# A change to a kernel

A Trainium2 kernel in Tile. Each change is traced through the code before it is run; then its result is given, and at the end why.

## The inputs

From the reference program:

~~~python
D_MODEL = 1024
BATCH = 1
SEQ = 256
DEPTH = 2
N_A_LAYERS = DEPTH // 2
N_B_LAYERS = DEPTH - N_A_LAYERS
N_DENSE_FFN = (DEPTH + 1) // 2
N_MOE_FFN = DEPTH // 2
D_RNN = D_MODEL
RNN_BLOCKS = 8
RNN_BLOCK_W = D_RNN // RNN_BLOCKS
CONV_W = 4
LRU_C = 8.0
MEM_TOKENS = 256
MEM_HEADS = 4
MEM_HEAD_DIM = D_MODEL // 8
MEM_W = MEM_HEADS * MEM_HEAD_DIM
DIFF_HEADS = 8
DIFF_HEAD_DIM = D_MODEL // 16
DIFF_V_DIM = 2 * DIFF_HEAD_DIM
DIFF_QK_W = DIFF_HEADS * 2 * DIFF_HEAD_DIM
DIFF_V_W = DIFF_HEADS * DIFF_V_DIM
Q_BLOCK = 128
FFN_DIM = (7 * D_MODEL) // 2
N_EXPERTS = 8
TOP_K = 2
EXPERT_DIM = FFN_DIM
MOE_BLOCK = 256
LN_EPS = 1e-5
DEEPNORM_ALPHA = (2.0 * DEPTH) ** 0.25
DEEPNORM_BETA = (8.0 * DEPTH) ** -0.25
kernel_name = "yoco_rglru_diffattn_moe_deepnorm"
~~~

The reference program's inputs, by name, type and shape:

~~~text
x: float32 [1, 256, 1024]
mem: float32 [1, 256, 1024]
a_w_in: float32 [1, 1024, 2560]
a_conv_w: float32 [1, 4, 1024]
a_conv_b: float32 [1, 1024]
a_w_rgate: float32 [1, 8, 128, 128]
a_b_rgate: float32 [1, 1024]
a_w_igate: float32 [1, 8, 128, 128]
a_b_igate: float32 [1, 1024]
a_lambda: float32 [1, 1024]
a_w_out: float32 [1, 1536, 1024]
w_kv_shared: float32 [1024, 2048]
b_w_q: float32 [1, 1024, 1536]
b_lambda: float32 [1, 4, 64]
b_subln_g: float32 [1, 128]
b_w_out: float32 [1, 1536, 1024]
mem_w_kv: float32 [2, 1024, 1024]
ffn_w13: float32 [1, 1024, 7168]
ffn_w2: float32 [1, 3584, 1024]
moe_router: float32 [1, 1024, 8]
moe_w13: float32 [1, 8, 1024, 7168]
moe_w2: float32 [1, 8, 3584, 1024]
ln_g: float32 [2, 2, 1024]
ln_b: float32 [2, 2, 1024]
~~~

## The kernel

This version passes the check below. Parts that the changes do not touch are left out, as marked.

~~~python
import math
from collections import deque
from contextlib import ExitStack
import concourse.bass as bass
import concourse.tile as tile
from concourse import mybir
from concourse.bass import ds
from concourse._compat import with_exitstack
F32 = mybir.dt.float32
F32R = mybir.dt.float32r
BF16 = mybir.dt.bfloat16
I32 = mybir.dt.int32
AF = mybir.ActivationFunctionType
OP = mybir.AluOpType
AX = mybir.AxisListType
ET = mybir.EngineType
T = 256
D = 1024
KT = D // 128
FFN = 3584
NE = 8
ALPHA = 4.0 ** 0.25
EPS = 1e-5
LAM_INIT = 0.8 - 0.6 * math.exp(-0.3)
BIG = 1.0e6
NJ = FFN // 512
N_RAW = 4
N_PARTS = 5
N_EARLY = 4
class Stream:
    def __init__(self, nc, free, room):
        self.nc, self.free, self.room = nc, deque(free), deque(room)
        self.todo, self.loaded, self.ready, self.hold = deque(), deque(), deque(), False
        self.known, self.half, self.pair = False, None, None
    def add(self, ap, a, b, cols=False, whole=False):
        self.todo.append((ap, a, b, cols, whole))
    def add_plain(self, dst, src):
        self.todo.append((src, dst, None, None, None))
    def load(self):
        while self.todo and (self.todo[0][2] is None or self.free):
            if callable(self.todo[0][0]) and not self.known:
                return
            ap, a, b, cols, whole = self.todo.popleft()
            if b is None:
                self.nc.sync.dma_start(a, ap)
                continue
            slot = self.free.popleft()
            pool, name, again = slot
            v = pool.tile([128, 2048], F32, name=name)[:, :a * b].rearrange("p (a b) -> p a b", a=a)
            self.nc.sync.dma_start(v, ap() if callable(ap) else ap)
            self.loaded.append(([v] if whole else self.halves(v, cols), cols, whole, slot))
    @staticmethod
    def halves(v, cols):
        a, b = v.shape[1:]
        if a == 1:
            return [v]
        return [v[:, :, h * b // 2:(h + 1) * b // 2] if cols else v[:, h * a // 2:(h + 1) * a // 2] for h in range(2)]
    def back(self, place):
        pool, name, again = place
        if again is self.room or again is True and type(name) is tuple:
            self.room.append((pool, name if type(name) is tuple else (name,), True))
        elif again:
            self.free.append(place)
    def uses(self, slots):
        return any(slot in slots for slot in list(self.free) + [l[3] for l in self.loaded] +
                   ([self.half[3]] if self.half else []))
    def tiles(self, place, n, m, parts):
        pool, names, _ = place
        if len(names) == 2:
            return [pool.tile([128, n, m], F32R, name=name) for name in names]
        t = pool.tile([128, 2048], F32R, name=names[0])[:, :parts * n * m]
        return t.rearrange("p (s a b) -> s p a b", s=parts, a=n)
    def split(self):
        nc = self.nc
        self.load()
        while self.room and not self.hold and (self.loaded or self.half):
            place = self.room.popleft()
            if self.half:
                hi, src, cols, slot, first, whole = self.half
                self.half = None
                lo = self.tiles(place, *src.shape[1:], 1)[0]
                nc.vector.tensor_sub(lo, src, hi.bitcast(F32))
                self.back(slot)
                pieces = list(zip(self.halves(hi, cols), self.halves(lo, cols)))
                pieces = [(*w, (first, place) if w is pieces[-1] else ()) for w in pieces]
                if whole == "pair" and not self.pair:
                    self.pair = pieces
                else:
                    if self.pair:
                        pieces = [w for two in zip(self.pair, pieces) for w in two]
                        self.pair = None
                    self.ready += pieces
            else:
                todo, cols, whole, slot = self.loaded[0]
                src = todo.pop(0)
                if not todo:
                    self.loaded.popleft()
                if whole:
                    hi = self.tiles(place, *src.shape[1:], 1)[0]
                    nc.scalar.activation(hi, src, AF.Copy)
                    self.half = hi, src, cols, slot, place, whole
                else:
                    if not todo:
                        self.back(slot)
                    hi, lo = self.tiles(place, *src.shape[1:], 2)
                    nc.scalar.activation(hi, src, AF.Copy)
                    nc.vector.tensor_sub(lo, src, hi.bitcast(F32))
                    self.ready.append((hi, lo, (place,)))
            self.load()
    def take(self, n):
        self.split()
        got = [self.ready.popleft() for _ in range(n)]
        for _, _, places in got:
            for place in places:
                self.back(place)
        return [g[:2] for g in got]
    def get(self):
        return self.take(1)[0]
@with_exitstack
def trunk(ctx, tc, x, mem, a_w_in, a_conv_w, a_conv_b, a_w_rgate, a_b_rgate, a_w_igate, a_b_igate,
# ... lines 121 to 123 left out
    PE, ACT, DVE, POOL, SP = nc.tensor, nc.scalar, nc.vector, nc.gpsimd, nc.sync
    const = ctx.enter_context(tc.tile_pool(name="const", bufs=1))
    rawp = ctx.enter_context(tc.tile_pool(name="raw", bufs=1))
    parts = ctx.enter_context(tc.tile_pool(name="parts", bufs=1))
    res = ctx.enter_context(tc.tile_pool(name="res", bufs=1))
    xr = ctx.enter_context(tc.tile_pool(name="xr", bufs=1))
    small = ctx.enter_context(tc.tile_pool(name="small", bufs=2))
    psum = ctx.enter_context(tc.tile_pool(name="psum", bufs=4, space=bass.MemoryType.PSUM))
    ctx.enter_context(tc.manual_schedule())
    def bank():
        return psum.tile([128, 512], F32, name="mm")
    turn_ = [0]
    def banks(which=None):
        turn_[0] ^= 1
        a = psum.tile([128, 1024], F32, name=f"acc{turn_[0] if which is None else which}", bufs=1)
        return [a[:, :512], a[:, 512:]]
    side, in_turn = deque(), [1]
    def tick(n=1):
        for _ in range(n):
            while side:
                g = side.popleft()
                try:
                    next(g)
                    side.append(g) if in_turn else side.appendleft(g)
                    break
                except StopIteration:
                    pass
    def drain(g=None):
        if g is None:
            while side:
                tick()
        else:
            for _ in g:
                pass
    def wslice(w, r0, nk, c0, nco):
        return w[r0:r0 + nk * 128, c0:c0 + nco].rearrange("(k p) f -> p k f", p=128)
    PLACE = {0: [(0, 0, 64)], 1: [(1, 0, 128), (1, 128, 8)], 5: [(5, 0, 64)], 6: [(6, 0, 64)], 7: [(7, 0, 64)]}
    for p in range(2, 5):
        PLACE[p] = [(p, 0, 128)]
    ids = {}
    def stages(p):
        for j in range(NJ + 1):
            if j < NJ:
                yield (p, "g", j)
                yield (p, "u", j)
            if j:
                yield (p, "w", j - 1)
    def chain(*places):
        out_ = []
        for p in places:
            s_ = list(stages(p))
            out_ = out_[:-1] + s_[:2] + out_[-1:] + s_[2:] if out_ else s_
        return out_
    def merge(a, b):
        out_, i = [], 0
        for n, x_ in enumerate(a):
            out_.append(x_)
            k = (n + 1) * len(b) // len(a)
            out_ += b[i:k]
            i = k
        return out_
    def join(a, b):
        return a[:-1] + b[:2] + a[-1:] + b[2:]
# ... lines 187 to 192 left out
    def expert_id(p):
        if p not in ids:
            ids[p] = nc.values_load(
                ord_i[0:1, p - 1:p], engines=[ET.SP], min_val=0, max_val=NE - 1,
                skip_runtime_bounds_check_because="one of the numbers 1 to 7, taken by a permutation")
        return ids[p]
    def stage_loads(seq, moving=()):
        def rows_(w, p, r0, nk, c0, n):
            if p == 0:
                return wslice(w[0, 0], r0, nk, c0, n)
            return lambda: w[0, ds(expert_id(p), 1), r0:r0 + nk * 128, c0:c0 + n].rearrange(
                "o (k p) f -> p (o k) f", p=128)
# ... lines 205 to 214 left out
    gl = res.tile([128, KT, T], F32, name="h0")
    x_t = res.tile([128, 2, D], F32, name="h1")
    for t in range(2):
        SP.dma_start(x_t[:, t], x[0, t * 128:(t + 1) * 128, :])
    def stream():
        return Stream(nc, [(rawp, f"raw{i}", True) for i in range(N_RAW)],
                      [(parts, (f"part{i}",), True) for i in range(N_PARTS)])
    st = stream()
    def add_w(w, c0, n):
        for i in range(n):
            st.add(wslice(w, 0, KT, c0 + i * 256, 256), 8, 256, True)
    def add_t(w, c0):
        for k in range(2):
            st.add(wslice(w, k * 512, 4, c0, 512), 4, 512)
    def add_rows(w, r0, n):
        for i in range(n):
            st.add(wslice(w, r0 + i * 256, 2, 0, D), 2, D)
# ... lines 232 to 234 left out
    st.late = len(st.todo)
# ... lines 236 to 259 left out
    jp = const.tile([128, 128], I32, name="jp")
    POOL.iota(jp, pattern=[[1, 128]], base=0, channel_multiplier=-1)
    rt = const.tile([128, KT, NE], F32, name="rt")
    POOL.dma_start(rt, moe_router[0].rearrange("(k p) e -> p k e", p=128))
    ident = const.tile([128, 128], F32, name="ident")
    DVE.tensor_scalar(ident, jp, 0.0, None, op0=OP.is_equal)
    before = const.tile([128, 128], BF16, name="before")
    DVE.tensor_scalar(before, jp, 0.0, None, op0=OP.is_gt)
    ones = const.tile([128, 128], BF16, name="ones")
    DVE.memset(ones, 1.0)
    slots = const.tile([128, 320], F32, name="slots")
    POOL.iota(slots, pattern=[[1, 320]], base=0, channel_multiplier=0, allow_small_or_imprecise_dtypes=True)
    b_rt = const.tile([128, NE], F32, name="b_rt")
    halves = const.tile([128, 8], F32, name="halves")
    DVE.memset(halves, -0.5)
    def keep_warm(n):
        p = bank().rearrange("p (a b) -> p a b", a=4)
        for _ in range(n):
            PE.matmul(p, lhsT=ones, rhs=ones[:, None].to_broadcast([128, 4, 128]), start=True, stop=True)
    def transpose_split(src, hi, lo, t):
        for h in range(2):
            p = bank().rearrange("p (k c) -> p k c", k=4)
            for k in range(4):
                PE.transpose(p[:, k], src[:, (4 * h + k) * 128:(4 * h + k + 1) * 128], ident)
            c = slice(t * 128, (t + 1) * 128)
            ACT.activation(hi[:, 4 * h:4 * h + 4, c], p, AF.Copy)
            DVE.tensor_sub(lo[:, 4 * h:4 * h + 4, c], p, hi[:, 4 * h:4 * h + 4, c].bitcast(F32))
    def feature_major(src, ts):
        for t in ts:
            if t is not None:
                transpose_split(src[:, t], x_hi, x_lo, t)
                st.hold = t == 0
            yield
    def mm3(o, l_hi, l_lo, r_hi, r_lo, start, stop):
        PE.matmul(o, lhsT=l_hi, rhs=r_hi, start=start, stop=False)
        PE.matmul(o, lhsT=l_hi, rhs=r_lo, start=False, stop=False)
        PE.matmul(o, lhsT=l_lo, rhs=r_hi, start=False, stop=stop)
    def w_piece(a_hi, a_lo):
        p = bank().rearrange("p (m c) -> p m c", m=2)
        for m in range(2):
            w_hi, w_lo = st.get()
            for k in range(KT):
                mm3(p[:, m], w_hi[:, k], w_lo[:, k], a_hi[:, k], a_lo[:, k], k == 0, k == KT - 1)
            if m == 0:
                tick()
        return p
    def t_pieces(a_hi, a_lo, per=1):
        p = [bank() for _ in range(2)]
        for h in range(4):
            w_hi, w_lo = st.get()
            for t in range(2):
                c = slice(t * 128, (t + 1) * 128)
                for k in range(2):
                    mm3(p[t], a_hi[:, 2 * h + k, c], a_lo[:, 2 * h + k, c], w_hi[:, k], w_lo[:, k],
                        h == 0 and k == 0, h == 3 and k == 1)
            if h < 3:
                tick(per)
        return p
    def rows_part(acc, w, l_hi, l_lo, kt, toks, first, last):
        w_hi, w_lo = w
        for t in toks:
            c = slice(t * 128, (t + 1) * 128)
            for h in range(2):
                f = slice(h * 512, (h + 1) * 512)
                mm3(acc[t][h], l_hi[:, kt, c], l_lo[:, kt, c], w_hi[:, 0, f], w_lo[:, 0, f], first, last)
    def load_gb(gb, layer, i):
        for s, v in enumerate((ln_g, ln_b)):
            row = v[layer, i:i + 1, :]
            POOL.dma_start(gb[:, s], row.to_broadcast([128, D]) if hasattr(row, "to_broadcast") else row)
        return gb
    def ln_head(r, gb):
        stats = small.tile([128, 2, 6], F32, name="stats")
        for h in range(2):
            DVE.bn_stats(stats[:, h], r[:, h * 512:(h + 1) * 512])
        mv = small.tile([128, 2], F32, name="mv")
        DVE.bn_aggr(mv, stats)
        var = small.tile([128, 1], F32, name="var")
        DVE.tensor_scalar(var, mv[:, 1:2], EPS, None, op0=OP.add)
        rstd = small.tile([128, 1], F32, name="rstd", bufs=3)
# ... lines 339 to 343 left out
    def ln_tail(r, rstd, gb, dst):
        for h in range(2):
            f = slice(h * 512, (h + 1) * 512)
            DVE.scalar_tensor_tensor(dst[:, f], r[:, f], rstd, gb[:, 1, f], op0=OP.mult, op1=OP.add)
    def ln_rows(r, gb, dst):
        ln_tail(r, ln_head(r, gb), gb, dst)
    def residual(r, acc_t, h_t):
        for h in range(2):
            f = slice(h * 512, (h + 1) * 512)
            DVE.scalar_tensor_tensor(r[:, f], h_t[:, f], ALPHA, acc_t[h], op0=OP.mult, op1=OP.add)
        return r
    pa = ExitStack()
    act = pa.enter_context(tc.tile_pool(name="act", bufs=1))
    x_hi = xr.tile([128, KT, T], F32R, name="x_hi")
    x_lo = xr.tile([128, KT, T], F32R, name="x_lo")
    vec = act.tile([128, 73], F32, name="vec")
    k1 = act.tile([128, 4, T], F32, name="k1")
    v1 = act.tile([128, 2, 512], F32, name="v1")
    def mem_attention(at, nb, turned, q, k, v, go, kept):
        p, sm = {}, {}
        pts = [a.rearrange("p (h m t) -> p h m t", h=2, m=2) for a in turned]
        mx, pair = {}, {}
        def scores(h0):
            pair[h0] = banks()
            mx[h0] = at.tile([128, 2, 2], F32, name="mx")
            for i in range(2):
                s = pair[h0][i].rearrange("p (t m) -> p t m", t=2)
                for t in range(2):
                    PE.matmul(s[:, t], lhsT=q[:, h0 + i, t * 128:(t + 1) * 128], rhs=k[:, h0 + i],
                              start=True, stop=True)
            for i in range(2):
                DVE.tensor_reduce(mx[h0][:, i], pair[h0][i].rearrange("p (t m) -> p t m", t=2), axis=AX.X, op=OP.max)
            DVE.tensor_scalar(mx[h0], mx[h0], -(128.0 ** -0.5), None, op0=OP.mult)
        def expo(h0):
            p[h0] = at.tile([128, D], F32, name="mem_t", bufs=nb).rearrange("p (i t m) -> p i t m", i=2, t=2)
            sm[h0] = at.tile([128, 2, 2], F32, name="sm")
            for i in range(2):
                for t in range(2):
                    ACT.activation(p[h0][:, i, t], pair[h0][i][:, t * T:(t + 1) * T], AF.Exp,
                                   bias=mx[h0][:, i, t:t + 1], scale=128.0 ** -0.5,
                                   accum_out=sm[h0][:, i, t:t + 1])
        def normalize(h0):
            DVE.reciprocal(sm[h0], sm[h0])
            for i in range(2):
                for t in range(2):
                    DVE.tensor_scalar(p[h0][:, i, t], p[h0][:, i, t], sm[h0][:, i, t:t + 1], None, op0=OP.mult)
        def turn(h0):
            pair[h0] = [bank(), bank()]
            for i in range(2):
                pt = pair[h0][i].rearrange("p (m t) -> p m t", m=2)
                for t in range(2):
                    for m in range(2):
                        PE.transpose(pt[:, m, t * 128:(t + 1) * 128], p[h0][:, i, t, m * 128:(m + 1) * 128], ident)
        def keep(h0):
            for i in range(2):
                ACT.activation(pts[h0 // 2][:, i], pair[h0][i].rearrange("p (m t) -> p m t", m=2), AF.Copy)
        def apply(h0):
            o = bank().rearrange("p (i t) -> p i t", i=2)
            for i in range(2):
                h = h0 + i
                for m in range(2):
                    PE.matmul(o[:, i], lhsT=v[:, m, h * 128:(h + 1) * 128], rhs=pts[h0 // 2][:, i, m],
                              start=m == 0, stop=m == 1)
            c = slice(8 + h0, 10 + h0)
            ACT.activation(cat_hi[:, c], o, AF.Copy)
            DVE.tensor_sub(cat_lo[:, c], o, cat_hi[:, c].bitcast(F32))
# ... lines 410 to 434 left out
    mp = memp.enter_context(tc.tile_pool(name="memp", bufs=1))
    mem_hi = mp.tile([128, KT, T], F32R, name="mem_hi")
    mem_lo = mp.tile([128, KT, T], F32R, name="mem_lo")
    catp = ExitStack()
    cp = catp.enter_context(tc.tile_pool(name="cat", bufs=1))
    cat_hi = cp.tile([128, 12, T], F32R, name="cat_hi")
    cat_lo = cp.tile([128, 12, T], F32R, name="cat_lo")
    l0 = ExitStack()
    lp = l0.enter_context(tc.tile_pool(name="l0", bufs=1))
    lt = l0.enter_context(tc.tile_pool(name="l0t", bufs=2))
    rows = lp.tile([73, 128], F32, name="rows")
# ... lines 446 to 453 left out
    w_ri = lp.tile([128, 2, 8, 128], F32, name="w_ri")
    mem_t = [lt.tile([128, D], F32, name="mem_t") for _ in range(2)]
# ... lines 456 to 471 left out
    sp8 = lp.tile([128, 8], F32, name="sp8")
    nsp8 = lp.tile([128, 8], F32, name="nsp8")
    q0 = lp.tile([128, 4, T], F32, name="q0")
    def vectors():
        p = bank()
        PE.transpose(p[:, :73], rows, ident[:73, :73])
        DVE.tensor_copy(vec, p[:, :73])
    def softplus():
        lam = vec[:, 56:64]
        m, e, d, s, s2, q = (lp.tile([128, 8], F32, name=f"sp{i}") for i in range(6))
        DVE.tensor_scalar(e, lam, -1.0, None, op0=OP.mult)
        DVE.tensor_scalar(m, e, 0.0, None, op0=OP.max)
        DVE.tensor_tensor(e, e, lam, op=OP.min)
        ACT.activation(e, e, AF.Exp)
        yield
        DVE.tensor_scalar(d, e, 2.0, None, op0=OP.add)
# ... lines 488 to 497 left out
        DVE.scalar_tensor_tensor(q, q, 1.0, s, op0=OP.add, op1=OP.mult)
        DVE.scalar_tensor_tensor(q, q, 2.0, m, op0=OP.mult, op1=OP.add)
        DVE.tensor_scalar(sp8, q, 8.0, None, op0=OP.mult)
# ... lines 501 to 503 left out
    def rnn_half(n0, zp):
        u = lp.tile([128, 4, T], F32, name="u")
        ga = lp.tile([128, 4, T], F32, name="ga")
        gi = lp.tile([128, 4, T], F32, name="gi")
        th = zp[:, :, 0:T]
        def conv(k):
            f = n0 + k
            DVE.tensor_scalar(u[:, k], zp[:, k, 0:T], vec[:, f:f + 1], vec[:, 32 + f:33 + f],
                              op0=OP.mult, op1=OP.add)
            for j in range(1, 4):
                DVE.scalar_tensor_tensor(u[:, k], zp[:, k, j:j + T], vec[:, 8 * j + f:8 * j + f + 1], u[:, k],
                                         op0=OP.mult, op1=OP.add)
        def gates(k):
            f = n0 + k
            p = bank().rearrange("p (g t) -> p g t", g=2)
            for g in range(2):
                PE.matmul(p[:, g], lhsT=w_ri[:, g, f], rhs=u[:, k], start=True, stop=True)
            ACT.activation(ga[:, k], p[:, 0], AF.Sigmoid, bias=vec[:, 40 + f:41 + f])
            ACT.activation(gi[:, k], p[:, 1], AF.Sigmoid, bias=vec[:, 48 + f:49 + f])
        def decay(k):
            f = n0 + k
            ACT.activation(ga[:, k], ga[:, k], AF.Exp, scale=nsp8[:, f:f + 1])
            DVE.tensor_mul(gi[:, k], gi[:, k], u[:, k])
            a2 = lt.tile([128, T], F32, name="a2")
            ACT.activation(a2, ga[:, k], AF.Square)
            DVE.scalar_tensor_tensor(th[:, k], a2, 1.0, th[:, k], op0=OP.add, op1=OP.mult)
# ... lines 530 to 561 left out
    def rec_half(half):
        zp = lp.tile([128, 4, T + 3], F32, name="zp")
# ... lines 564 to 592 left out
    ma = mem_attention(lt, 2, [lp.tile([128, 1024], F32, name=f"pts{i}") for i in range(2)], q0, k1, v1, lambda: bool(got_v), kept)
# ... lines 594 to 612 left out
        st.hold = True
# ... lines 614 to 617 left out
    h1 = res.tile([128, 2, D], F32, name="h0")
    for t, r, gb in w_out(lambda: load_gb(lp.tile([128, 2, D], F32, name="w_ri"), 0, 0),
                          (0, 1, 2, 3, 8, 9, 10, 11, 4, 5, 6, 7), {8: ma, 4: r1}, x_t,
                          lambda: lt.tile([128, D], F32, name="mem_t"),
# ... lines 622 to 632 left out
    dp = dn.enter_context(tc.tile_pool(name="dn", bufs=2))
    lnp = dn.enter_context(tc.tile_pool(name="ln1", bufs=2))
    dp1 = dn.enter_context(tc.tile_pool(name="dn1", bufs=1))
    gb = load_gb(dp1.tile([128, 2, D], F32, name="gb"), 0, 1)
    acc = [banks() for _ in range(2)]
    hid = {}
    def swiglu_pair(j, i):
        if i == 0:
            hid[j] = (dp.tile([128, 4, T], F32R, name="h_hi"), dp.tile([128, 4, T], F32R, name="h_lo"))
        g = w_piece(x_hi, x_lo)
        s = dp.tile([128, 2, T], F32, name="s")
        ACT.activation(s, g, AF.Silu)
        v = w_piece(x_hi, x_lo)
        DVE.tensor_mul(s, s, v)
        a, b = hid[j]
        c = slice(2 * i, 2 * i + 2)
        ACT.activation(a[:, c], s, AF.Copy)
        DVE.tensor_sub(b[:, c], s, a[:, c].bitcast(F32))
# ... lines 651 to 658 left out
    st.hold = True
    h2 = res.tile([128, 2, D], F32, name="h1")
    for t in range(2):
        for k in range(4):
            rows_part(acc, w[k], *hid[NJ - 1], k, (t,), False, k == 3)
        r = residual(lnp.tile([128, D], F32, name="r"), acc[t], h1[:, t])
# ... lines 665 to 672 left out
    cp = catp.enter_context(tc.tile_pool(name="cat1", bufs=1))
    cat_hi = cp.tile([128, 12, T], F32R, name="cat_hi")
    cat_lo = cp.tile([128, 12, T], F32R, name="cat_lo")
    l1 = ExitStack()
    lp = l1.enter_context(tc.tile_pool(name="l1", bufs=1))
    l1t = ExitStack()
    lt = l1t.enter_context(tc.tile_pool(name="l1t", bufs=2))
    kd = lp.tile([128, 8, T], F32, name="kd")
    qd = lp.tile([128, 8, T], F32, name="qd")
    vd = lp.tile([128, 2, D], F32, name="vd")
    q1 = lp.tile([128, 4, T], F32, name="q1")
    wt = lp.tile([128, 8, 384], F32, name="wt")
# ... lines 685 to 689 left out
    dist = lp.tile([128, 384], BF16, name="dist")
    DVE.tensor_add(dist, nd, mask)
    tilt = lp.tile([128, 8, 128], BF16, name="tilt")
    for h in range(8):
        DVE.tensor_scalar(tilt[:, h], ident, 2.0 ** (2 - h), None, op0=OP.mult)
    lv = lp.tile([128, 4, 64], F32, name="lv")
    POOL.dma_start(lv.rearrange("p a b -> p (a b)"),
                   b_lambda[0].rearrange("a b -> (a b)")[None, :].to_broadcast([128, 256]))
    nlam = lp.tile([128, 1], F32, name="nlam")
    gsub = lp.tile([128, 1], F32, name="gsub")
    def lam():
        t2 = lp.tile([128, 2, 64], F32, name="t2")
        DVE.tensor_mul(t2, lv[:, 0:4:2], lv[:, 1:4:2])
        s2 = lp.tile([128, 2], F32, name="s2")
        DVE.tensor_reduce(s2, t2, axis=AX.X, op=OP.add)
# ... lines 705 to 712 left out
    EX, SM = {}, {}
    SPAN = (slice(0, 128), slice(128, 384))
    def diff_scores(h):
        b = PB[h] = banks()
        for c in range(2):
            PE.matmul(b[c][:, :384], lhsT=tilt[:, h], rhs=dist, start=True, stop=False)
        for t in range(2):
            for c in range(2):
                r = slice(c * 64, (c + 1) * 64)
                PE.matmul(b[c][:, SPAN[t]], lhsT=qd[r, h, t * 128:(t + 1) * 128], rhs=kd[r, h, :128 * (t + 1)],
                          start=False, stop=t == 1)
    MX, PB = {}, {}
    def diff_max(h):
        mx = MX[h] = lt.tile([128, 2, 2], F32, name="mx2")
        for c in range(2):
            for t in range(2):
                DVE.tensor_reduce(mx[:, t, c:c + 1], PB[h][c][:, SPAN[t]], axis=AX.X, op=OP.max)
        DVE.tensor_scalar(mx, mx, -(64.0 ** -0.5), None, op0=OP.mult)
    def diff_exp(h):
        mx, b = MX[h], PB[h]
        s = EX[h] = lt.tile([128, D], F32, name="mem_t", bufs=4)[:, :768].rearrange("p (c k) -> p c k", c=2)
        sm = SM[h] = lt.tile([128, 2, 2], F32, name="sm2")
        for t in range(2):
            for c in range(2):
                ACT.activation(s[:, c, SPAN[t]], b[c][:, SPAN[t]], AF.Exp, bias=mx[:, t, c:c + 1], scale=64.0 ** -0.5,
                               accum_out=sm[:, t, c:c + 1])
    def diff_weights(h):
        s, sm = EX[h], SM[h]
        DVE.reciprocal(sm, sm)
        DVE.tensor_scalar(sm[:, :, 1:2], sm[:, :, 1:2], nlam, None, op0=OP.mult)
        for t in range(2):
            ks = SPAN[t]
            DVE.tensor_scalar(s[:, 0, ks], s[:, 0, ks], sm[:, t, 0:1], None, op0=OP.mult)
            DVE.scalar_tensor_tensor(s[:, 0, ks], s[:, 1, ks], sm[:, t, 1:2], s[:, 0, ks], op0=OP.mult, op1=OP.add)
    def diff_turn(h):
        PB[h] = bank()[:, :384]
        for b in range(3):
            PE.transpose(PB[h][:, b * 128:(b + 1) * 128], EX[h][:, 0, b * 128:(b + 1) * 128], ident)
# ... lines 751 to 770 left out
    def diff_out(h0):
# ... lines 772 to 774 left out
        def turn(t, sq):
            p = bank().rearrange("p (i e) -> p i e", i=4)
            for i in range(4):
                PE.transpose(p[:, i], sq[:, i], ident)
            og = lt.tile([128, 4, 128], F32, name="og", bufs=1)
            ACT.activation(og, p, AF.Copy, scale=gsub)
            c = slice(t * 128, (t + 1) * 128)
            ACT.activation(cat_hi[:, h0:h0 + 4, c], og, AF.Copy)
            DVE.tensor_sub(cat_lo[:, h0:h0 + 4, c], og, cat_hi[:, h0:h0 + 4, c].bitcast(F32))
        for t in range(2):
# ... lines 785 to 794 left out
            sq = lt.tile([128, 4, 128], F32, name="sq")
            ACT.activation(sq, o.rearrange("p (i e) -> p i e", i=4), AF.Square)
            ms = lt.tile([128, 4], F32, name="ms")
            DVE.tensor_reduce(ms, sq, axis=AX.X, op=OP.add)
            DVE.tensor_scalar(ms, ms, 1.0 / 128.0, EPS, op0=OP.mult, op1=OP.add)
            POOL.tensor_tensor(ms, ms, halves[:, 0:4], op=OP.pow)
            DVE.tensor_tensor(sq, o.rearrange("p (i e) -> p i e", i=4),
                              ms[:, :, None].to_broadcast([128, 4, 128]), op=OP.mult)
# ... lines 803 to 805 left out
        for t in range(2):
            turn(t, turns[t])
            yield
    for i in range(2):
# ... lines 810 to 827 left out
    for c in range(2):
# ... lines 829 to 835 left out
        tick()
    st.free += [(xr, "x_hi", True), (xr, "x_lo", st.room)]
    for item in stage_loads(moe_seq, (1,)):
        st.add(*item)
    rr = lp.tile([128, 2, D], F32, name="qd")
    rr = [rr[:, t] for t in range(2)]
    h3 = res.tile([128, 2, D], F32, name="h0")
    ahead = []
    for t, r, gb in w_out(lambda: load_gb(lp.tile([128, 2, D], F32, name="kd"), 1, 0),
                          (8, 9, 10, 11, 0, 1, 2, 3, 4, 5, 6, 7), {0: outs[0], 4: outs[1]}, h2,
                          lambda: rr.pop(0)):
        ahead.append((r, ln_head(r, gb)))
        if t == 0:
            ln_tail(*ahead[0], gb, h3[:, 0])
    l1t.close()
    hp = ctx.enter_context(tc.tile_pool(name="hp", bufs=1, side="right"))
    st.free += [(hp, "h3_hi", False), (hp, "h3_lo", False)]
    st.load()
    hT = lp.tile([128, 2, KT, 128], F32, name="vd")
    lgp = bank()[:, :16].rearrange("p (t e) -> p t e", t=2)
    for t in range(2):
# ... lines 857 to 864 left out
        if t:
            ln_tail(*ahead[1], gb, h3[:, 1])
    l1.close()
    catp.close()
    pa.close()
    mo = ctx.enter_context(tc.tile_pool(name="mo", bufs=1))
    mw = ctx.enter_context(tc.tile_pool(name="mw", bufs=2))
    late = {}
    def mt():
        if "mt" not in late:
            assert not st.uses(early)
            ep.close()
            late["mt"] = ctx.enter_context(tc.tile_pool(name="mt", bufs=2))
        return late["mt"]
    st.hold = False
    st.room.append((res, ("h1",), True))
    ep = ExitStack()
    rp = ep.enter_context(tc.tile_pool(name="early", bufs=1))
    early = [(rp, f"e{i}", False) for i in range(N_EARLY)]
    st.free += early
    st.load()
    S = lambda n, *shape: mo.tile([128, *shape], F32, name=n)
# ... lines 887 to 895 left out
        DVE.tensor_reduce(mr, l, axis=AX.X, op=OP.max)
        c = S(f"c{r}", 2, 8)
        DVE.tensor_tensor(c, l, bc(mr), op=OP.is_equal)
        DVE.scalar_tensor_tensor(c, c, -8.0, i8, op0=OP.mult, op1=OP.add)
        mn = S(f"mn{r}", 2)
        DVE.tensor_reduce(mn, c, axis=AX.X, op=OP.min)
        DVE.tensor_tensor(c, c, bc(mn), op=OP.is_equal)
# ... lines 903 to 907 left out
    mb = mo.tile([128, 2, 8], BF16, name="mb")
# ... lines 909 to 917 left out
    DVE.tensor_add(val, val, ct[:, :16].rearrange("p (t e) -> p t e", t=2))
    rank = S("rank", 2, 8)
    gate = S("gate", 2, 8)
    disp = mo.tile([128, 2, 7, 128], F32R, name="disp")
    GROUP = ([(0, 0, 64)], [(1, 0, 128)], [(1, 128, 8), (7, 0, 64)], [(6, 0, 64), (5, 0, 64)],
             [(2, 0, 128)], [(3, 0, 128)], [(4, 0, 128)])
    where = {b: (g, 64 * i) for g, bs in enumerate(GROUP) for i, b in enumerate(bs)}
    where[1, 128, 8] = 2, 24
    def dispatch(b, rank=rank):
        p, base, n = b
        g, c = where[b]
        for t in range(2):
            if n == 8:
                DVE.tensor_scalar(disp[:, t, g, 0:64], slots[:, 0:64], -1.0, None, op0=OP.is_equal)
                DVE.tensor_scalar(disp[:, t, g, c + n:c + 2 * n], slots[:, base:base + n], rank[:, t, p:p + 1], None,
                                  op0=OP.is_equal)
            DVE.tensor_scalar(disp[:, t, g, c:c + n], slots[:, base:base + n], rank[:, t, p:p + 1], None,
                              op0=OP.is_equal)
    dispatch((0, 0, 64), val)
    ord_i = mo.tile([1, NE - 1], I32, name="ord_i")
    cs_i = mo.tile([1, NE + 1], I32, name="cs_i")
    fold = mo.tile([128, 64], F32, name="fold")
    POOL.tensor_add(fold, ident[:, 0:64], ident[:, 64:128])
    y = h3
    h3_parts = []
    def plan():
        d = S("d", 2)
# ... lines 945 to 959 left out
        DVE.tensor_reduce(pos, cmp, axis=AX.X, op=OP.add)
# ... lines 961 to 966 left out
        DVE.tensor_reduce(ordr, cmp, axis=AX.X, op=OP.add)
        POOL.tensor_copy(ord_i, ordr[0:1])
        st.known = True
        yield
        tmp = S("tmp", 2, q, q)
# ... lines 972 to 975 left out
        for bs in PLACE.values():
            for b in bs:
                if b[0]:
                    dispatch(b)
            if bs[0][0] % 2:
                yield
# ... lines 982 to 1000 left out
        yield
        room = S("room", NE)
        for p in range(NE):
            POOL.memset(room[:, p:p + 1], float(sum(b[2] for b in PLACE[p])))
        POOL.tensor_sub(cs, cs, room)
        over = S("over", 1)
        DVE.tensor_reduce(over, cs, axis=AX.X, op=OP.max)
        yield
        DVE.tensor_scalar(over, over, 0.0, None, op0=OP.max)
        DVE.tensor_scalar(cs, cs, 0.0, None, op0=OP.max)
# ... lines 1011 to 1013 left out
        h3_parts.extend(hp.tile([128, 2, D], F32R, name=f"h3_{s}") for s in ("hi", "lo"))
        hi, lo = h3_parts
        for t in range(2):
            ACT.activation(hi[:, t], h3[:, t], AF.Copy)
            DVE.tensor_sub(lo[:, t], h3[:, t], hi[:, t].bitcast(F32))
            yield
        for t in range(2):
            ACT.activation(y[:, t], h3[:, t], AF.Copy, scale=ALPHA)
            yield
    class Block:
        def __init__(self, b):
            self.key, (self.place, self.base, self.n) = b, b
            self.group, self.col = where[b]
            self.wide = self.n == 128
            self.cols = (0, 64) if self.n == 8 else (self.col, self.n)
            self.rows = 64 if self.n == 8 else 128
            self.bank = int(self.place in (0, 5, 6, 7))
            self.h, self.ready = {}, False
        def room(self, shape, dtype, name):
            if "mt" in late or not st.uses(early):
                pool, bufs = mt(), {"hs": 4}.get(name, 2)
            else:
                pool, name = mw, {"xs": "ys0", "gs": "sg", "us": "sg", "sh": "y_hi", "hs": "hd"}[name]
                bufs = 1 if name[0] == "y" else 2
            return pool.tile(shape, dtype, name=name, bufs=bufs)
    quick, slow, beat = deque(), deque(), [0]
    def step(q):
        while q:
            try:
                next(q[0])
                return
            except StopIteration:
                q.popleft()
    def beat_():
        beat[0] += 1
        step(quick)
        if beat[0] % 2 or beat[0] < 4 * head:
            step(slow)
    def gather_first(b):
        b.x = b.room([128, KT, 128], F32R, "xs")
        for k0, n in ((0, 2), (2, 2), (4, 4)):
            p = bank()[:, :n * 64].rearrange("p (k c) -> p k c", k=n)
            for k in range(n):
                f = slice((k0 + k) * 128, (k0 + k + 1) * 128)
                for t in range(2):
                    PE.matmul(p[:, k], lhsT=h3[:, t, f], rhs=disp[:, t, b.group, 0:64].bitcast(F32),
                              start=t == 0, stop=t == 1)
            hi, lo = [b.x[:, k0:k0 + n, c:c + 64] for c in (0, 64)]
            ACT.activation(hi, p, AF.Copy)
            DVE.tensor_sub(lo, p, hi.bitcast(F32))
    moving = []
    def gather(g0, wide, blocks):
        yield from gather_(g0, wide, blocks)
        for b in blocks:
            b.ready = True
    def gather_(g0, wide, blocks):
        for b in blocks:
            if b.place == 1 and b.base == 0:
                moving.append(mw.tile([128, KT, 2, 136], F32R, name="xg"))
            elif b.n == 8:
                pass
            elif b.wide:
                b.x = mw.tile([128, 2, KT, 128], F32R, name="xg").rearrange("p s k c -> s p k c")
            else:
                b.x = b.room([128, KT, 128], F32R, "xs")
        ng = 1 if wide else 2
        for k2 in range(KT // 2):
            for s, src in enumerate(h3_parts):
                p = bank()[:, :ng * 256].rearrange("p (k g c) -> p k g c", k=2, g=ng)
                for k in range(2):
                    f = slice((2 * k2 + k) * 128, (2 * k2 + k + 1) * 128)
                    for t in range(2):
                        PE.matmul(p[:, k], lhsT=src[:, t, f], rhs=disp[:, t, g0:g0 + ng], start=t == 0, stop=t == 1)
                for b in blocks:
                    i = p[:, :, b.group - g0, b.col:b.col + b.n]
# ... lines 1089 to 1095 left out
                yield
    def project(o, b, w, kts, w_hi, w_lo, first, last):
        for i, kt in enumerate(kts):
            a, z = first and i == 0, last and i == len(kts) - 1
            for h in range(len(o)):
                f = slice(h * 512, (h + 1) * 512)
                if b.wide:
                    mm3(o[h], w[0][:, kt], w[1][:, kt], w_hi[:, i, f], w_lo[:, i, f], a, z)
                else:
                    PE.matmul(o[h], lhsT=w[:, kt], rhs=w_hi[:, i, f], start=a, stop=False)
                    PE.matmul(o[h], lhsT=w[:, kt], rhs=w_lo[:, i, f], start=False, stop=z)
    def hidden(b, j):
        yield
        if b.wide:
# ... lines 1110 to 1114 left out
            if (b.place, j) == (4, NJ - 1):
                hd = [mt().tile([128, 4, 128], F32R, name="hs", bufs=4) for _ in range(2)]
            else:
                hd = mw.tile([128, 2, 4, 128], F32R, name="hd").rearrange("p s i c -> s p i c")
# ... lines 1119 to 1135 left out
    def back(b, pool, dtype=F32R, name="dt", bufs=1):
        pt = bank()[:b.rows, :T]
        c, n = b.cols
        for t in range(2):
            for r in range(0, b.rows, n):
                PE.matmul(pt[r:r + n, t * 128:(t + 1) * 128],
                          lhsT=disp[:, t, b.group, c:c + n].bitcast(F32), rhs=ident, start=True, stop=True)
        dt = pool.tile([128, T], dtype, name=name, bufs=bufs)[:b.rows]
        ACT.activation(dt, pt, AF.Copy)
        return dt
    def onto_y(b, t, h, o):
        f = slice(h * 512, (h + 1) * 512)
        DVE.scalar_tensor_tensor(y[:, t, f], o, gate[:, t, b.place:b.place + 1], y[:, t, f], op0=OP.mult, op1=OP.add)
    def finish(b):
        dt = back(b, mw)
        yield
        for h in range(2):
            a = b.ys[:, h * 512:(h + 1) * 512]
            y_hi = mw.tile([128, 512], F32R, name="y_hi", bufs=1)[:b.rows]
            y_lo = mw.tile([128, 512], F32R, name="y_lo", bufs=1)[:b.rows]
# ... lines 1156 to 1166 left out
    def run_moving(b, rest, kind, j, s):
        x_ = moving[0]
        v = mw.tile([128, 4, 136], F32, name="sg")
        if kind == "g":
            b.sg = v
        else:
            hd = mw.tile([128, 4, 272], F32R, name="hd")
# ... lines 1174 to 1200 left out
    def run_stage(blocks, kind, j, s):
        if kind == "w":
# ... lines 1203 to 1216 left out
            for b in blocks:
                if b is last and j == NJ - 1:
                    return
                if j == 0 and b.apart or j == NJ - 1 and not b.apart:
                    b.ys = (mt() if b.apart or b.bank else mw).tile(
# ... lines 1222 to 1234 left out
        for k in range(4):
            w_hi, w_lo = s.get()
            for b, p in zip(blocks, o):
                project([p], b, b.x, (2 * k, 2 * k + 1), w_hi, w_lo, k == 0, k == 3)
            beat_()
        for b, p in zip(blocks, o):
            if kind == "g":
                if b.wide:
                    b.sg = mw.tile([128, 512], F32, name="sg")
                    ACT.activation(b.sg, p, AF.Silu)
                else:
                    b.gs = b.room([128, 512], F32, "gs")
                    ACT.activation(b.gs, p, AF.Copy)
            else:
                if b.wide:
                    DVE.tensor_mul(b.sg, b.sg, p)
                else:
                    b.us = b.room([128, 512], F32, "us")
                    ACT.activation(b.us, p, AF.Copy)
                quick.append(hidden(b, j))
    def run_experts(seq, blocks, s, hooks):
        for n, (p, kind, j) in enumerate(seq):
            for f in hooks.get((p, kind, j), ()):
                f()
            run_stage(blocks[p], kind, j, s)
    blocks = {p: [Block(b) for b in bs] for p, bs in PLACE.items()}
    last, = blocks[4]
    last.bank = 1
# ... lines 1263 to 1265 left out
    def ask(*a):
        return lambda: slow.append(gather(*a))
    def wait_slow():
        while slow:
            step(slow)
    def gathered(*bs):
        def wait():
            while not all(b.ready for b in bs):
                step(slow)
        return wait
    gb = []
    rows = []
    def late_rows():
        for name, v in (("gs", ln_g), ("us", ln_b)):
            for h in range(2):
                rows.append(mt().tile([128, 512], F32, name=name)[0:1])
                POOL.dma_start(rows[-1], v[1, 1:2, h * 512:(h + 1) * 512])
    def late_gb():
        def spread():
            gb.extend(mt().tile([128, D], F32, name="xs", bufs=2) for _ in range(2))
            for i, row in enumerate(rows):
                p = bank()
                PE.matmul(p, lhsT=slots[0:1, 1:2].to_broadcast([1, 128]), rhs=row, start=True, stop=True)
                yield
                ACT.activation(gb[i // 2][:, i % 2 * 512:(i % 2 + 1) * 512], p, AF.Copy)
        slow.append(spread())
    hooks = {
        (2, "g", 0): [gathered(*blocks[2])],
# ... lines 1294 to 1302 left out
        (4, "g", 3): [late_gb],
        (4, "u", NJ - 1): [wait_slow, lambda: setattr(last, "dt", back(last, mt(), F32, "sh", 2))],
    }
    slow += [plan(), gather(4, True, blocks[2])]
# ... lines 1307 to 1310 left out
    with tc.If(more > 0):
        rooms = {p: sum(b[2] for b in bs) for p, bs in PLACE.items()}
        most = {p: T if p < 2 else 2 * T // p for p in PLACE}
        for p, base in ((p, base) for p in PLACE for base in range(rooms[p], most[p], 128)):
            c = nc.values_load(cs_i[0:1, p:p + 1], min_val=0, max_val=2 * T,
                               skip_runtime_bounds_check_because="a count of at most 256 tokens")
            with tc.If(c > base - rooms[p]):
                key = (p, base, 128)
                where[key] = (0, 0)
                dispatch(key)
                b = Block(key)
                b.bank = 0
                for _ in gather(0, True, [b]):
                    pass
                ids.clear()
                seq = chain(p)
                s2 = stream()
                s2.known = True
                for item in stage_loads(seq):
                    s2.add(*item)
# ... lines 1331 to 1334 left out
    ys = [mt().tile([128, 512], F32, name=n) for n in ("gs", "us")]
# ... lines 1336 to 1345 left out
    def rstd(var):
        r = small.tile([128, 1], F32, name="rstd", bufs=3)
        POOL.tensor_tensor(r, var, halves[:, 0:1], op=OP.pow)
        return r
    stats = small.tile([128, 2, 6], F32, name="stats")
    for h in range(2):
        DVE.bn_stats(stats[:, h], y[:, 0, fs[h]])
    mv = [small.tile([128, 2], F32, name="mv") for _ in range(2)]
    DVE.bn_aggr(mv[0], stats)
    var = [small.tile([128, 1], F32, name="var") for _ in range(2)]
    DVE.tensor_scalar(var[0], mv[0][:, 1:2], EPS, None, op0=OP.add)
    dev = [rstd(var[0])]
    scrap = mt().tile([128, D], F32, name="ys1", bufs=1)
    less = small.tile([128, 1], F32, name="rstd", bufs=3)
# ... lines 1360 to 1371 left out
_INS = ["x", "mem", "a_w_in", "a_conv_w", "a_conv_b", "a_w_rgate", "a_b_rgate", "a_w_igate", "a_b_igate",
        "a_lambda", "a_w_out", "w_kv_shared", "b_w_q", "b_lambda", "b_subln_g", "b_w_out", "mem_w_kv",
        "ffn_w13", "ffn_w2", "moe_router", "moe_w13", "moe_w2", "ln_g", "ln_b"]
def kernel(**inputs):
# ... lines 1376 to 1380 left out
    for name in _INS:
        a = _np.ascontiguousarray(inputs[name])
        arrays[f"in_{name}"] = a
        args.append(nc.dram_tensor(f"in_{name}", a.shape, mybir.dt.from_np(a.dtype), kind="ExternalInput").ap())
    args.append(nc.dram_tensor("out_0", (1, T, D), F32, kind="ExternalOutput").ap())
# ... lines 1386 to 1390 left out
~~~

## The check

Each version is built for the chip and then run in the instruction-level simulator with its race detector on. The run must end, and the outputs must be finite and agree with the reference within bounds. A version can fail by a data race, a semaphore race, a deadlock, NaN or inf, wrong values, a read of memory that it has not written, or a refusal by the build. The simulator fills memory that was never written with NaN and refuses most reads of bytes that still belong to an earlier tile. Tile gives a tile its slot at its first write; tiles of one tag take their slots in the order in which the code first writes them, while other ready work may be reordered; a deadlock over slots is found when the kernel is built.

## Change 1, to the kernel above

~~~diff
--- before.py
+++ after.py
@@ -31,7 +31,7 @@
     def __init__(self, nc, free, room):
         self.nc, self.free, self.room = nc, deque(free), deque(room)
         self.todo, self.loaded, self.ready, self.hold = deque(), deque(), deque(), False
-        self.known, self.half, self.pair = False, None, None
+        self.known, self.half, self.turn, self.uppers = False, None, 0, deque()
     def add(self, ap, a, b, cols=False, whole=False):
         self.todo.append((ap, a, b, cols, whole))
     def add_plain(self, dst, src):
@@ -48,7 +48,7 @@
             pool, name, again = slot
             v = pool.tile([128, 2048], F32, name=name)[:, :a * b].rearrange("p (a b) -> p a b", a=a)
             self.nc.sync.dma_start(v, ap() if callable(ap) else ap)
-            self.loaded.append(([v] if whole else self.halves(v, cols), cols, whole, slot))
+            self.loaded.append(([v] if whole is True else self.halves(v, cols), cols, whole, slot))
     @staticmethod
     def halves(v, cols):
         a, b = v.shape[1:]
@@ -63,48 +63,75 @@
             self.free.append(place)
     def uses(self, slots):
         return any(slot in slots for slot in list(self.free) + [l[3] for l in self.loaded] +
-                   ([self.half[3]] if self.half else []))
+                   ([self.half[3]] if self.half else []) + [u[3] for u in self.uppers])
     def tiles(self, place, n, m, parts):
         pool, names, _ = place
         if len(names) == 2:
             return [pool.tile([128, n, m], F32R, name=name) for name in names]
         t = pool.tile([128, 2048], F32R, name=names[0])[:, :parts * n * m]
         return t.rearrange("p (s a b) -> s p a b", s=parts, a=n)
+    def piece(self):
+        todo, cols, whole, slot = self.loaded[0]
+        if whole == "pair":
+            if len(self.loaded) < 2:
+                return None
+            second = self.loaded[1]
+            first, self.turn = self.turn == 0, 1 - self.turn
+            if first:
+                src = todo.pop(0)
+                return src, cols, whole, None if todo else slot
+            src = second[0].pop(0)
+            if second[0]:
+                return src, cols, whole, None
+            self.loaded.popleft()
+            self.loaded.popleft()
+            return src, cols, whole, second[3]
+        src = todo.pop(0)
+        if not todo:
+            self.loaded.popleft()
+        return src, cols, whole, None if todo else slot
+    def upper(self):
+        src, _, whole, slot = self.piece()
+        assert whole is False
+        place = self.room.popleft()
+        hi, lo = self.tiles(place, *src.shape[1:], 2)
+        self.nc.scalar.activation(hi, src, AF.Copy)
+        self.uppers.append((hi, lo, src, slot, place))
+    def lower(self):
+        hi, lo, src, slot, place = self.uppers.popleft()
+        self.nc.vector.tensor_sub(lo, src, hi.bitcast(F32))
+        if slot:
+            self.back(slot)
+        self.ready.append((hi, lo, (place,)))
     def split(self):
         nc = self.nc
         self.load()
         while self.room and not self.hold and (self.loaded or self.half):
-            place = self.room.popleft()
             if self.half:
-                hi, src, cols, slot, first, whole = self.half
+                hi, src, cols, slot, first = self.half
                 self.half = None
+                place = self.room.popleft()
                 lo = self.tiles(place, *src.shape[1:], 1)[0]
                 nc.vector.tensor_sub(lo, src, hi.bitcast(F32))
                 self.back(slot)
                 pieces = list(zip(self.halves(hi, cols), self.halves(lo, cols)))
-                pieces = [(*w, (first, place) if w is pieces[-1] else ()) for w in pieces]
-                if whole == "pair" and not self.pair:
-                    self.pair = pieces
-                else:
-                    if self.pair:
-                        pieces = [w for two in zip(self.pair, pieces) for w in two]
-                        self.pair = None
-                    self.ready += pieces
+                self.ready += [(*w, (first, place) if w is pieces[-1] else ()) for w in pieces]
             else:
-                todo, cols, whole, slot = self.loaded[0]
-                src = todo.pop(0)
-                if not todo:
-                    self.loaded.popleft()
-                if whole:
+                got = self.piece()
+                if not got:
+                    break
+                src, cols, whole, slot = got
+                place = self.room.popleft()
+                if whole is True:
                     hi = self.tiles(place, *src.shape[1:], 1)[0]
                     nc.scalar.activation(hi, src, AF.Copy)
-                    self.half = hi, src, cols, slot, place, whole
+                    self.half = hi, src, cols, slot, place
                 else:
-                    if not todo:
-                        self.back(slot)
                     hi, lo = self.tiles(place, *src.shape[1:], 2)
                     nc.scalar.activation(hi, src, AF.Copy)
                     nc.vector.tensor_sub(lo, src, hi.bitcast(F32))
+                    if slot:
+                        self.back(slot)
                     self.ready.append((hi, lo, (place,)))
             self.load()
     def take(self, n):
@@ -864,6 +891,10 @@
         keep_warm((6, 15)[t])
         if t:
             ln_tail(*ahead[1], gb, h3[:, 1])
+            st.lower()
+        else:
+            for _ in range(3):
+                st.upper()
     l1.close()
     catp.close()
     pa.close()
@@ -915,6 +946,7 @@
         PE.matmul(ct[:, 16:24], lhsT=ones, rhs=mb[:, t], start=t == 0, stop=t == 1)
     val = S("val", 2, 8)
     DVE.tensor_scalar(val, mb, -BIG, BIG, op0=OP.mult, op1=OP.add)
+    st.lower()
     DVE.tensor_add(val, val, ct[:, :16].rearrange("p (t e) -> p t e", t=2))
     rank = S("rank", 2, 8)
     gate = S("gate", 2, 8)
@@ -934,6 +966,7 @@
             DVE.tensor_scalar(disp[:, t, g, c:c + n], slots[:, base:base + n], rank[:, t, p:p + 1], None,
                               op0=OP.is_equal)
     dispatch((0, 0, 64), val)
+    st.lower()
     ord_i = mo.tile([1, NE - 1], I32, name="ord_i")
     cs_i = mo.tile([1, NE + 1], I32, name="cs_i")
     fold = mo.tile([128, 64], F32, name="fold")
@@ -973,12 +1006,20 @@
             POOL.tensor_tensor(tmp[:, t], sel, val[:, t, None, 1:].to_broadcast([128, q, q]), op=OP.mult)
         DVE.tensor_reduce(rank[:, :, 1:], tmp, axis=AX.X, op=OP.add)
         yield
+        dispatch(*PLACE[2])
+        yield
+        h3_parts.extend(hp.tile([128, 2, D], F32R, name=f"h3_{s}") for s in ("hi", "lo"))
+        hi, lo = h3_parts
+        for t in range(2):
+            ACT.activation(hi[:, t], h3[:, t], AF.Copy)
+            DVE.tensor_sub(lo[:, t], h3[:, t], hi[:, t].bitcast(F32))
+            yield
+        yield from gather(4, True, blocks[2])
         for bs in PLACE.values():
             for b in bs:
-                if b[0]:
+                if b[0] not in (0, 2):
                     dispatch(b)
-            if bs[0][0] % 2:
-                yield
+                    yield
         g1 = S("g1", 2)
         POOL.tensor_scalar(g1, d, 1.0, None, op0=OP.add)
         DVE.reciprocal(g1, g1)
@@ -1011,12 +1052,6 @@
         POOL.tensor_copy(cs_i[:, :NE], cs[0:1])
         POOL.tensor_copy(cs_i[:, NE:], over[0:1])
         yield
-        h3_parts.extend(hp.tile([128, 2, D], F32R, name=f"h3_{s}") for s in ("hi", "lo"))
-        hi, lo = h3_parts
-        for t in range(2):
-            ACT.activation(hi[:, t], h3[:, t], AF.Copy)
-            DVE.tensor_sub(lo[:, t], h3[:, t], hi[:, t].bitcast(F32))
-            yield
         for t in range(2):
             ACT.activation(y[:, t], h3[:, t], AF.Copy, scale=ALPHA)
             yield
@@ -1303,7 +1338,7 @@
         (4, "g", 3): [late_gb],
         (4, "u", NJ - 1): [wait_slow, lambda: setattr(last, "dt", back(last, mt(), F32, "sh", 2))],
     }
-    slow += [plan(), gather(4, True, blocks[2])]
+    slow.append(plan())
     run_experts(moe_seq, blocks, st, hooks)
     wait_slow()
     more = nc.values_load(cs_i[0:1, NE:NE + 1], min_val=0, max_val=2 * T,
~~~

### Trace

1. Hunks, in order.
- `__init__`: `pair` goes; `turn` and the deque `uppers` come.
- `load`: a `"pair"` load is now stored as halves.
- `uses`: also counts the slots held in `uppers`.
- New `piece`, `upper`, `lower`; `split` rewritten. Tags touched include `part0..4`, `h1`, `x_lo`, and the raw slots.
- Router loop: three `upper()` at t=0, one `lower()` at t=1.
- Two more `lower()`: after `val`, and after `dispatch((0, 0, 64), val)`.
- `plan`: `dispatch(*PLACE[2])`, the `h3_parts` tiles and `gather(4, True, blocks[2])` move forward; the other dispatches yield once per block.
- `slow` receives only `plan()`.

2. Does a `"pair"` keep its piece order? Take loads A and B, two halves each. Trip 1: `turn` 0, A0, A's `todo` still holds one, slot None. Trip 2: `turn` 1, `second[0].pop(0)` gives B0. Trip 3: A1, A's slot is returned, A stays at `loaded[0]` with an empty list. Trip 4: B1, both are popped, B's slot is returned and `turn` is 0. The old `for two in zip(self.pair, pieces)` gave A0, B0, A1, B1. The sequence is equal.

3. Does a half fit its place? `tiles(place, *src.shape[1:], 2)` takes `parts * n * m` of 2048. A half of a 2048-element load is 1024 elements, doubled 2048. It fits exactly, and each piece returns its own place in `take`.

4. Can `if not got: break` starve `take`? It needs `loaded` to hold one entry. The four raw slots and `x_hi` go back to `free`, and `self.load()` runs at the start of `split` and after each trip. With one entry loaded, other slots are free, so loading goes on unless `todo` is empty or the first callable load is not `known`. A pair is two consecutive loads, and the moving place is an expert chosen in `plan` and loaded only after `st.known = True`. How `stage_loads` sets the flag is left out.

5. Is a slot refilled while still being read? In `split`, `self.back(slot)` now follows the `tensor_sub`, so the last read is issued before the refill. In `upper` the slot stays in the tuple until `lower` has issued its `tensor_sub`. A's slot may be reloaded while the emptied A entry remains listed; that entry has no view left to read. `uses` then errs only towards True.

6. The uppers by hand. `piece` gives load 0 half 1 (its slot), load 1 half 0 (None), load 1 half 1 (its slot). Each takes one place by `self.room.popleft()`. Are three there? N_PARTS is 5. A `st.hold = True` is printed between the gaps at 594 to 612 and 614 to 617, indented as a function's line ahead of the `w_out` uses; the rest of `w_out` is left out. With hold set, and at most a piece or two split ahead, three remain. `assert whole is False` depends on `stage_loads`, left out; place 0 is not in `(1,)`, and the default in `add` is False.

7. Are three uppers matched by three lowers before the next `take`? One in `if t:`, one after `val`, one after the dispatch: three, FIFO through `uppers.popleft()`. `run_experts` comes later, so `ready` has these three pieces, in order, before `split` appends the next. Between them, `st.load()` only loads into free slots, and the uppers' slots are not free.

8. Legality: `upper` is a ScalarE copy SBUF to SBUF, `lower` a VectorE subtract of two SBUF tensors, both over 128 partitions from partition 0. The Trainium skill warns that two SBUF inputs in different quadrants can hang a later VectorE instruction; here both start in quadrant 0. Same-engine and cross-engine waits are made from tile accesses, so `lower` waits for the ScalarE write of `hi`.

9. New order in `plan`. `dispatch((2, 0, 128))` reads `rank[:, t, 2:3]`, written by `DVE.tensor_reduce(rank[:, :, 1:], ...)` just before. `where[(2, 0, 128)]` is (4, 0), and `gather(4, True, ...)` reads `disp[:, t, 4:5]`, written for all 128 columns. `h3_parts` is filled in the preceding trips. `blocks` is bound before the first `step`. Nothing here is read before it is written.

10. Does any consumer lose an ordering? Later `gather` calls made through `ask` are appended to `slow` behind `plan()`, so their dispatches come first. `gathered(*blocks[2])` now stops in the middle of `plan`; the rest (`gate`, `cs_i`, `y` scaled by ALPHA) follows on later beats. `wait_slow()` precedes the load of `cs_i`. Where `finish` is queued is left out; place 0 has 21 stages of work before its end, against a few dozen plan steps, so `gate` and `y` have ample time.

11. The tag question: `st.free += [(hp, "h3_hi", False), (hp, "h3_lo", False)]` gives these slots to expert loads, and `h3_parts` takes the same tags with one buffer. If `h3_parts` were written before the last split of those loads, ScalarE would wait for a reader queued behind work that waits for it: a deadlock. When are they split? With four raw slots and `x_hi` refilled first, `h3_lo` holds roughly load 7 or 8, pieces 13 to 16. Places are five parts, `h1` and later `x_lo`, about seven. At get n, about n - 1 + 7 pieces are split, so the loads are done by about get 8 to 10.

12. When does `plan` reach the tiles? Printed yields before them are after `known`, after `rank`, after `dispatch(*PLACE[2])`: at least step 4. Lines 945 to 959 and 961 to 966 are left out and may hold further yields; `head` is left out too, and it decides whether a step comes on every beat or every odd one. The printed lines do not show an inversion; this stays the narrowest margin.

13. Other reuse: tag `xg` has two buffers and block 2 still takes the first. Dispatches after the gather write `disp` groups other than 4, and their order among themselves is kept, so the clearing for `n == 8` still precedes `(7, 0, 64)`, whose block follows in PLACE. `y[:, t]` is scaled after `h3_parts` and `gather_first` have read `h3`.

14. Weighing: the stream rewrite preserves piece order and sizes, gives each slot back after its last read is issued, and the moved gather has its inputs written. The riskiest new access is the early first write of `h3_hi` and `h3_lo`, over raw loads split some seven pieces ahead; the `yield` lines ahead of it and the lookahead in `while self.room and not self.hold` speak for it, though part of the count is unseen. The forecast is a pass, with a build-time deadlock over those tags as the likeliest alternative.

Verdict before the run: it passes the check (chance of passing: 62 in 100).

### Result

The version deadlocked.

~~~text
DeadlockException: Deadlock detected!
Tile h3_hi_5588 (needed by I-5590, InstActivation from kernel.py::1014) is waiting for a slot of tag 'h3_hi' (without tag= or offset=, a tile's tag is its name) of pool 'hp' (bufs=1); all of that tag's slots are held by h3_hi_5334.
Tile x_hi_5671 (needed by I-5672, InstDMACopy from kernel.py::50) is waiting for a slot of tag 'x_hi' (without tag= or offset=, a tile's tag is its name) of pool 'xr' (bufs=1); all of that tag's slots are held by x_hi_5424.
If the tiles on a line above must be live at the same time, raise bufs= for their tag or give some of them another tag.
  line 1421, in kernel: with tile.TileContext(nc) as tc:
~~~

## Trying a fix

The copy into `hi`, I-5590, needs `h3_hi_5588` from `hp` (bufs=1), while the expert load `h3_hi_5334` holds the slot. That load's last reader, a `tensor_sub`, comes later in the in-order VectorE queue, behind the `tensor_sub` that waits for I-5590. `x_hi_5671`, a refill in `load`, waits for `x_hi_5424`, likely stuck behind the same copy. Steps 11 and 12 of the trace looked here but trusted the `yield` lines. With `x_hi`, `x_lo` and four raw slots filled first, `h3_hi` and `h3_lo` are likely loads 6 and 7, pieces 12 to 15; seven places split piece 15 only around get 10. The change moved `h3_parts.extend(...)` ahead of most dispatches and the gate work, so it likely comes earlier. The repair must tie that first write to the stream's state, right before the tiles, not to a count of yields.

~~~diff
--- before.py
+++ after.py
@@ -1009,4 +1009,9 @@
         dispatch(*PLACE[2])
         yield
+        undone = deque(b for bs in PLACE.values() for b in bs if b[0] not in (0, 2))
+        while st.uses([(hp, "h3_hi", False), (hp, "h3_lo", False)]):
+            if undone:
+                dispatch(undone.popleft())
+            yield
         h3_parts.extend(hp.tile([128, 2, D], F32R, name=f"h3_{s}") for s in ("hi", "lo"))
         hi, lo = h3_parts
@@ -1016,9 +1021,7 @@
             yield
         yield from gather(4, True, blocks[2])
-        for bs in PLACE.values():
-            for b in bs:
-                if b[0] not in (0, 2):
-                    dispatch(b)
-                    yield
+        while undone:
+            dispatch(undone.popleft())
+            yield
         g1 = S("g1", 2)
         POOL.tensor_scalar(g1, d, 1.0, None, op0=OP.add)
~~~

`uses` stays true while either slot is free, loaded, half split or among the uppers, so every reader of both loads is issued before the new tiles are written. Waiting steps carry out other dispatches in their old order. The new risk is `gathered(*blocks[2])`: it would spin for ever if reached before those loads are split, but the earlier kernel also had to write `h3_parts` by then. A later `gate` or `y`, or another hidden fault, weighs less. Chance of passing: 80 in 100.

The patched version passed the check.

The run confirms that the reordered program builds and passes the check, though it was not run on a chip; it does not test the load numbers or get 10, which rest partly on left-out lines. The patch cures the fault, giving up part of the gather's lead. "must tie that first write to the stream's state" is too strong: the kernel before the change passed with no printed line but its yields to delay that write.

## Why change 1 failed

Tile releases a slot only after the last access to its tile. If the order is fixed, as `tc.manual_schedule()` fixes it here, and that access is queued on an engine behind an instruction that needs the slot, or behind one that waits for such an instruction, neither can proceed. Before the change, nine printed yields preceded the `extend` (known, rank, places 1, 5, 7 and 3, then three more), and by then the loads had been split. In the printed lines only that distance protected the pair of tags; they show no test of the stream in `plan`.

On a chip. The build stops while the instructions are being ordered, so no program exists and nothing reaches a chip.

The trace in hindsight. Steps 11 and 12 stated the right hazard, then step 12 closed it with "The printed lines do not show an inversion". Step 11's own numbers show one as reachable: the borrowed loads are split by "about get 8 to 10", while `plan` may reach the tiles from step 4. `beat_` gives a step on every beat, or at worst on odd beats, so step 4 falls on beat 4 to 7. Only further yields could delay it, and step 12 leaned on that possibility.

No step compared the count with the old place, which was the tenth step or later by printed yields. Nothing in the change replaced that delay, and no printed line tied `plan` to the progress of the stream. `uses` was at hand for that, and the printed lines call it only with `early`.

Step 14 then took lookahead and yields as support, although those are the quantities that disagree.

To carry over. When a change moves a tile's first write earlier in a generator and its one-buffer tag is lent to a load stream, count the steps to that write against the step at which the borrowed loads are split, and look for a line that waits for the loan to end.
